# A change to a kernel

A Trainium2 kernel in raw Bass. Each change is traced through the code before it is run; then its result is given, and at the end why.

## The inputs

From the reference program:

~~~python
D_MODEL = 1024
BATCH = 1
SEQ = 512
DEPTH = 1
CTX_LEN = 256
GRID_W = 64
EXPAND = 2
D_INNER = EXPAND * D_MODEL
D_FOURIER = D_INNER // 4
FOURIER_GROUP = 64
N_FOURIER_GROUPS = D_FOURIER // FOURIER_GROUP
D_SSD = D_INNER - D_FOURIER
SSD_HEAD_DIM = 64
N_SSD_HEADS = D_SSD // SSD_HEAD_DIM
N_BC_GROUPS = 4
HEADS_PER_GROUP = N_SSD_HEADS // N_BC_GROUPS
D_STATE = 128
CONV_K = 3
CONV_CH = D_SSD + 2 * N_BC_GROUPS * D_STATE
CHUNK = 128
D_PROJ = 2 * D_FOURIER + D_SSD + CONV_CH + 2 * N_SSD_HEADS
PROJ_SPLITS = (D_FOURIER, 2 * D_FOURIER, 2 * D_FOURIER + D_SSD, 2 * D_FOURIER + D_SSD + CONV_CH)
EPS = 1e-6
DEPTH_2 = 2
HEAD_DIM = 64
HG_HEADS = 4
HG_WIDTH = HG_HEADS * HEAD_DIM
HG_CHUNK = 64
ATT_HEADS = 8
ATT_KV_HEADS = 2
ATT_WIDTH = ATT_HEADS * HEAD_DIM
ATT_KV_WIDTH = ATT_KV_HEADS * HEAD_DIM
WINDOW = 128
ROPE_THETA = 10000.0
SG_GROUPS = 4
SG_WIDTH = SG_GROUPS * HEAD_DIM
SG_CHUNK = 128
MIX_WIDTH = HG_WIDTH + ATT_WIDTH + SG_WIDTH
D_FF = 2816
N_NORMS = 8
def setup_inputs(seed=0):
    out = dict(first_inputs(seed))
    for name, value in second_inputs(seed + 1).items():
        if name != "x":
            out[name + "_2"] = value
    return out
def setup_inputs(seed=0):
    import zlib
    import numpy as np
    out = dict(_drawn_inputs(seed))
    spreads = {}
    factors = {'ctx': 8.0,
     'c_ctx': 8.0,
     'conv_b': 4.689,
     'd_skip': 4.04,
     'ssd_norm_w': 2.971,
     'b_fourier': 24.215,
     'attn_sinks_2': 8.0,
     'sg_ln_gain_2': 3.16,
     'hgrn_norm_gain_2': 3.584}
    for name, (base, spread) in spreads.items():
        noise = np.random.default_rng([zlib.crc32(name.encode()), seed]).standard_normal(out[name].shape)
        drawn = base * np.exp(spread * noise) if base else spread * noise
        out[name] = __import__('jax').numpy.asarray(drawn.astype(out[name].dtype))
    for name, factor in factors.items():
        out[name] = (out[name] * factor).astype(out[name].dtype)
    return out
~~~

## The kernel

This version passes the check below. Parts that the changes do not touch are left out, as marked.

~~~python
from contextlib import ExitStack
import numpy as np
import concourse.bass as bass
from concourse import mybir
F32 = mybir.dt.float32
F32R = mybir.dt.float32r
I32 = mybir.dt.int32
U8 = mybir.dt.uint8
ALU = mybir.AluOpType
ACT = mybir.ActivationFunctionType
AX = mybir.AxisListType
P = 128
SEQ = 512
# ... lines 14 to 67 left out
    bank, earlier, last, ring = [], [], {}, 0
# ... lines 69 to 92 left out
    def done(self, name, *keys, bank_of=None):
        s = self.sem(name)
        self.n[name] += 1
        for key in keys:
            assert (name, key) not in self.values, (name, key)
            self.values[name, key] = self.n[name]
        if bank_of is not None:
            self.freed[bank_of] = (name, self.n[name])
        return s, 1
    def after(self, name, key):
        if self.counted is None:
            return self.sem(name), 1
        return self.sem(name), self.counted[0][name, key]
# ... lines 106 to 110 left out
LEVELS = [1, 2, 4, 8, 16, 32, 64]
# ... lines 112 to 116 left out
def fixed_tables():
# ... lines 118 to 129 left out
    levels = np.zeros((P, len(LEVELS) + 1, P), np.float32)
    levels[:, 0] = p == f
    for n, b in enumerate(LEVELS):
        levels[:, n + 1] = (p // (2 * b) == f // (2 * b)) & (p % (2 * b) < b) & (f % (2 * b) >= b)
# ... lines 134 to 144 left out
    return table, levels.reshape(P, -1), dft_c, np.ascontiguousarray(dft_t.reshape(P, -1))
# ... lines 146 to 151 left out
def build(nc, a, out, counted, stages):
# ... lines 153 to 155 left out
    with ctx:
        ev = Events(nc, ctx, counted)
        done, after, bank_free = ev.done, ev.after, ev.bank_free
        base = -(-nc.sbuf_base // 32) * 32
        def at(name, offset, shape, dt=F32):
            return nc.alloc_sbuf_tensor_at(name, [P, *shape], dt, offset=base + offset)
        def loads(*names):
            return {n: ctx.enter_context(nc.semaphore(f"loaded_{n}")) for n in names}
        KB = 1024
# ... lines 165 to 172 left out
        DYN = CONST + 15 * KB
        table = at("table", CONST, [C_COLS])
        masks = at("masks", CONST + 5 * KB, [len(LEVELS) + 1, P], U8)
# ... lines 176 to 178 left out
        masks_f = at("masks_f", DYN + 28 * KB, [len(LEVELS) + 1, P])
        par2 = at("par2", CONST + 6 * KB, [DEPTH, P2_COLS])
        lower = at("lower", CONST + 6 * KB + 640, [DEPTH, 2, 2])
        small = at("small", CONST + 6 * KB + 704, [80])
        cos_t = at("cos_t", CONST + 7 * KB, [SEQ])
        sin_t = at("sin_t", CONST + 9 * KB, [SEQ])
        inv_rms = at("inv_rms", CONST + 11 * KB, [SEQ])
        sq_sum = at("sq_sum", CONST + 13 * KB, [SEQ])
        tmp = [at(f"tmp{i}", DYN + 88 * KB + 2 * KB * i, [SEQ]) for i in range(3)]
        SM = DYN + 94 * KB
        act_hi = at("act_hi", DYN, [FT, SEQ], F32R)
        act_lo = at("act_lo", DYN + 44 * KB, [FT, SEQ], F32R)
        y_dyn = at("y_dyn", DYN, [KT, SEQ])
        z = at("z", DYN, [IN_T, SEQ])
        mixpar = at("mixpar", DYN + 36 * KB, [M2_COLS])
        MX = DYN + 39 * KB
        gate_b = at("gate_b", MX, [2, SEQ])
        key_k = at("key_k", MX + 4 * KB, [2, SEQ])
        diff = at("diff", MX + 8 * KB, [2, SEQ])
        q_dec = at("q_dec", MX + 12 * KB, [2, SEQ])
        k_dec = at("k_dec", MX + 16 * KB, [2, SEQ])
        hg_att = at("hg_att", MX + 20 * KB, [4, SEQ])
        k_tok = at("k_tok", MX + 28 * KB, [2, 4, P])
        v_tok = at("v_tok", MX + 32 * KB, [2, 4, P])
        state = at("state", MX + 36 * KB, [3, 2, P])
        tot = at("tot", MX + 48 * KB, [2, 4])
        e_tot = at("e_tot", MX + 48 * KB + 32, [2, 4])
        hg_o = at("hg_o", MX + 40 * KB, [2, SEQ])
        va_tok = at("va_tok", MX, [4, P])
        scores = [at(f"scores{i}", MX + 2 * KB * (8 + i), [2, 2 * P]) for i in range(3)]
        probs_t = [at(f"probs_t{i}", MX + 2 * KB * (3 + i), [2, 2, P]) for i in range(2)]
        mask_r = at("mask_r", MX + 22 * KB, [2 * P], F32R)
        ident_r = at("ident_r", MX + 23 * KB, [P], F32R)
        stat = [at(f"stat{i}", MX + 14 * KB + 64 * i, [7, 2]) for i in range(3)]
        ln_sq = at("ln_sq", MX + 44 * KB, [2, SEQ])
        sg_tok = ln_sq[:, :, :].rearrange("p g (n f) -> p (g n) f", f=2 * P)
        sg_w = at("sg_w", SM, [4, P])
        ctx_raw = at("ctx_raw", DYN + 56 * KB, [KT, CTX])
        ctx_hi = at("ctx_hi", DYN + 40 * KB, [KT, CTX], F32R)
        ctx_lo = at("ctx_lo", DYN + 48 * KB, [KT, CTX], F32R)
        x_sq = at("x_sq", DYN, [KT, SEQ])
        ctx_sq = at("ctx_sq", DYN + 16 * KB, [KT, CTX])
        x_scaled = at("x_scaled", DYN, [KT, SEQ])
        ctx_scaled = at("ctx_scaled", DYN + 64 * KB, [KT, CTX])
        x_tok = at("x_tok", DYN, [4, D_SSD])
        b_x = at("b_x", DYN + 24 * KB, [4, SEQ])
        c_x = at("c_x", DYN + 32 * KB, [4, SEQ])
        dt = [None, at("dt1", 91 * KB, [SEQ + CTX]), at("dt2", DYN + 91 * KB, [SEQ + CTX]), at("dt3", DYN + 88 * KB, [SEQ + CTX])]
        dt_raw = at("dt_raw", 88 * KB, [SEQ + CTX])
        ctx_tok = at("ctx_tok", DYN + 64 * KB, [2, D_SSD])
        ctx_b_tok = at("ctx_b_tok", DYN + 76 * KB, [2, 4 * P])
        conv = [at(f"conv{i}", DYN + (80 + 3 * i) * KB, [SEQ + CTX]) for i in range(2)]
        ctx_weighted = [at(f"ctx_weighted{i}", DYN + (80 + 3 * i) * KB, [2, GC]) for i in range(2)]
        cum = at("cum", CONST + 7 * KB, [SEQ + CTX])
# ... lines 233 to 281 left out
        bank = [banks[:, i] for i in range(8)]
# ... lines 283 to 397 left out
        def _(act):
# ... lines 399 to 449 left out
            def log_and_exp():
                act.preload_act_table_set("natural_log_exp_and_others")
            def inverse_root(*sums):
                for key, n, src, dst in sums:
                    act.wait_ge(*after("summed", key))
                    act.activation(dst, src, ACT.Ln, scale=1.0 / n, bias=eps).then_inc(*done("log", key))
                for key, n, src, dst in sums:
                    act.wait_ge(*after("log", key))
                    act.activation(dst, dst, ACT.Exp, scale=-0.5).then_inc(*done("inverse", key))
            def y_out(stage, q, k, y):
                log_and_exp()
# ... lines 461 to 471 left out
            def hgrn_gates(layer):
                act.wait_ge(*after("z", (layer, 3)))
                act.activation(gate_b[:, :, :], z[:, 2:4], ACT.Sigmoid)
                act.activation(key_k[:, :, :], z[:, 2:4], ACT.Sigmoid, scale=-1.0).then_inc(*done("hg_act", ("hg_sig", layer)))
            def hgrn_logs(layer):
                log_and_exp()
                act.wait_ge(*after("hg_step", ("hg_ln_in", layer)))
                act.activation(diff[:, :, :], diff[:, :, :], ACT.Ln)
                act.activation(q_dec[:, :, :], q_dec[:, :, :], ACT.Ln).then_inc(*done("hg_act", ("hg_ln", layer)))
            def hgrn_decays(layer, n):
                b = LEVELS[n - 1]
                act.wait_ge(*after("hg_diff", (layer, n)))
                d = diff[:, :, :].rearrange("p g (r s) -> p (g r) s", s=2 * b)
                act.activation(d[:, :, b:2 * b], d[:, :, b:2 * b], ACT.Exp)
                act.activation(d[:, :, 0:b], d[:, :, 0:b], ACT.Exp, scale=-1.0)\
                    .then_inc(*done("hg_exp", (layer, n)))
            def hgrn_chunk_decays(layer):
                act.wait_ge(*after("hg_diff", (layer, "end")))
                act.activation(diff[:, :, :], diff[:, :, :], ACT.Exp)
                act.activation(e_tot[:, :, :], tot[:, :, :], ACT.Exp)
                act.activation(gate_b[:, :, :], gate_b[:, :, :], ACT.Exp).then_inc(*done("hg_exp", (layer, "end")))
            def hgrn_tokens(layer):
                for g in range(2):
                    for name, b, tok in (("hg_kt", 4 + g, k_tok), ("hg_vt", 6 + g, v_tok)):
                        act.wait_ge(*after(name, (layer, g)))
                        act.activation(tok[:, g], bank[b].rearrange("p (n f) -> p n f", f=P), ACT.Copy)\
                            .then_inc(*done(name + "ok", (layer, g)))
            def hgrn_out(layer):
                for g in range(2):
                    act.wait_ge(*after("hg_o", (layer, g)))
                    act.activation(hg_o[:, g], bank[6 + g], ACT.Copy).then_inc(*done("hg_act", ("hg_o_copied", (layer, g))))
# ... lines 503 to 510 stand in the diff
                    mix_high(layer, g, hg_o[:, g])
            def attention(layer):
                act.activation(ident_r[:], ident, ACT.Copy)
                act.activation(mask_r[:], table[:, C_AMASK:C_AMASK + 2 * P], ACT.Copy, scale=1.0 / SCALE)\
                    .then_inc(*done("att_exp", (layer, "mask")))
                act.wait_ge(*after("att_vt", layer))
                act.activation(va_tok[:, :, :], mix_bank[1][:].rearrange("p (n f) -> p n f", f=P), ACT.Copy)\
                    .then_inc(*done("att_vtok", layer))
                def exps(i):
                    w0 = P if i % 4 == 0 else 0
                    st, sc = stat[i % 3], scores[i % 3]
                    act.wait_ge(*after("att_shift", (layer, i)))
                    if i >= 3:
                        act.wait_ge(*after("att_turned", (layer, i - 3)))
                    for e in range(2):
                        act.activation(sc[:, e, w0:], bank[2 * (i % 2) + e][:, w0:2 * P], ACT.Exp, bias=st[:, 1, e:e + 1],
                                       scale=SCALE, accum_out=st[:, 3, e:e + 1])
                    act.activation(st[:, 4], st[:, 2], ACT.Exp).then_inc(*done("att_exp", (layer, i)))
                def turned(i):
                    k0 = 1 if i % 4 == 0 else 0
                    act.wait_ge(*after("att_turned", (layer, i)))
                    act.activation(probs_t[i % 2][:, :, k0:], turn_bank[i % 2][:].rearrange(
                        "p (e k f) -> p e k f", e=2, f=P)[:, :, k0:], ACT.Copy).then_inc(*done("att_pt", (layer, i)))
                def heads_out(t):
                    act.wait_ge(*after("att_o", (layer, t)))
                    mix_high(layer, 4 + t, mix_bank[t % 2][:])
                for i in range(16 + 2):
                    if i < 16:
# ... lines 539 to 549 stand in the diff
                act.activation(ln_sq[:, :, :], z[:, 10:12], ACT.Square).then_inc(*done("sg_act", ("ln_sq", layer)))
            def gating_tokens(layer):
                for g in range(2):
                    act.wait_ge(*after("sg_pe", ("sg_vt", (layer, g))))
                    act.activation(sg_tok[:, :, g * P:(g + 1) * P], acc[2 + g][:].rearrange("p (n f) -> p n f", f=P),
                                   ACT.Copy).then_inc(*done("sg_act", ("sg_tok", (layer, g))))
            def gating_high(layer):
                for g in range(2):
                    act.wait_ge(*after("mix_out", (layer, 2 + g)))
                    mix_high(layer, 2 + g, z[:, 8 + g])
            def first_block_act():
                act.dma_start(par1[:, :], a["par1"]).then_inc(ld["par1"], 16)
                load_tables()
                act.dma_start(h[:, :, :], a["x"].rearrange("p (k t) -> p k t", t=SEQ)).then_inc(ld["h"], 16)
                act.dma_start(ctx_raw[:, :, :], a["ctx"].rearrange("p (k t) -> p k t", t=CTX)).then_inc(ld["ctx"], 16)
                act.dma_start(dft_c[:, :], a["dft_c"]).then_inc(ld["dft_c"], 16)
                act.wait_ge(ld["par1"], 16)
                act.activation(c_silu[:, :, :], par1[:, P1_C:P1_C + 2 * KT].rearrange("p (k c) -> p k c", c=2), ACT.Silu)\
                    .then_inc(*done("c_silu", 0))
                act.wait_ge(*after("c_silu", 0))
                act.activation(c_parts[:, :, 0:2], c_silu[:, :, :], ACT.Copy).then_inc(*done("c_silu", "high"))
                log_and_exp()
                def ada_high(u):
# ... lines 573 to 600 left out
                inverse_root(("x", D, norm_bank[:], inv_rms[:]), ("ctx", D, mix_bank[0][:, 0:CTX], sq_sum[:, 0:CTX]))
# ... lines 602 to 661 left out
                for v in range(-6, HEADS):
# ... lines 663 to 691 left out
                    if v in SUM_SLOTS:
                        gs = SUM_SLOTS.index(v)
                        inverse_root((("ssd", gs), 3 * P, bank[3], tmp[0][:]))
                    if g < GROUPS and j == 5:
                        act.wait_ge(*after("zs", 3 * g + 2))
                        act.activation(zs[:, 3 * g:3 * g + 3], zs[:, 3 * g:3 * g + 3], ACT.Silu).then_inc(*done("zs_silu", g))
                        log_and_exp()
                group_squares(GROUPS - 1)
                high_parts(units_at("out1", 0) + SLOTS)
                for t in range(KT, MIX_T):
                    if t == MIX_T - 3:
                        inverse_root((("ssd", GROUPS - 1), 3 * P, bank[3], tmp[0][:]))
                    mix1_high_part(t)
                act.dma_start(h[:, :, :], a["x"].rearrange("p (k t) -> p k t", t=SEQ)).then_inc(ld["x_again"], 16)
                for m in range(KT):
# ... lines 707 to 709 left out
                    if m == 3:
                        turn_angles()
                        log_and_exp()
# ... lines 713 to 742 left out
            def step_sizes():
                log_and_exp()
# ... lines 745 to 805 left out
            for layer in range(DEPTH):
                for s in range(4):
                    q = (layer, s)
                    if s == 3:
                        act.dma_start(ple_raw[:, :, :], a["ple"][layer].rearrange("p (k t) -> p k t", t=SEQ))\
                            .then_inc(ld[f"ple{layer}"], 16)
                    norm_in(q, par2[:, layer, P2_NORM + 16 * s:P2_NORM + 16 * s + KT])
                    high_parts(units_to(q) + SLOTS + 3)
                    inverse_root((("pre", q), D, norm_bank[:], inv_rms[:]))
                    high_parts(units_to(q) + SLOTS + 4)
                    if s in (0, 2):
                        gu = ("gu", layer, s // 2)
                        for j in range(FT):
                            tile_ready(gu, 2 * j + 1, KT)
                            act.wait_ge(*after("gate_scaled", (q, j)))
                            act.activation(tmp[0][:], tmp[0][:], ACT.Silu).then_inc(*done("silu", (q, j)))
                            act.wait_ge(*after("act_formed", (q, j)))
                            act.activation(act_hi[:, j], tmp[1][:], ACT.Copy).then_inc(*done("act_high", (q, j)))
                            if j == 0:
                                high_parts(units_to(q) + SLOTS + 5)
                        y_out(("down", layer, s // 2), q, FT, y_over_x)
                    elif s == 1:
                        act.dma_start(mixpar[:, :], a["mixpar"][layer]).then_inc(ld[f"mix{layer}"], 16)
                        def projected(m):
                            tile_ready(("in2", layer), m, KT)
                        for m in range(4):
                            projected(m)
# ... lines 833 to 857 stand in the diff
                        for m in range(KT):
                            tile_ready(("gate", layer), m, KT)
                            if m == 3:
                                act.wait_ge(ld[f"ple{layer}"], 16)
                                act.activation(ple_hi[:, :, :], ple_raw[:, :, :], ACT.Copy)\
                                    .then_inc(*done("ple_high", layer))
                            act.wait_ge(*after("gate2_scaled", (layer, m)))
                            act.activation(y_dyn[:, m], tmp[m % 2][:], ACT.Sigmoid)\
                                .then_inc(*done("gate2", (layer, m)))
                        log_and_exp()
                        for m in range(KT):
                            tile_ready(("proj", layer), m, PLE_T)
                            act.wait_ge(*after("y_formed", (q, m)))
                            squares("y_sq", q, m, y_dyn[:, m])
                        inverse_halves(("post", q))
            high_parts(units)
        @block.vector
        def _(v):
            def sq_add(name, q, k):
                if k == KT - 1 and name != "h_sq":
                    return
                v.wait_ge(*after(name, (q, k)))
                if 0 < k < KT - (name != "h_sq"):
# ... lines 881 to 915 left out
            def hgrn_clear(layer):
                v.memset(hg_att[:, :, :], 0.0)
                v.memset(k_dec[:, :, :], 0.0)
                v.memset(state[:, :, :, :], 0.0).then_inc(*done("hg_step", ("hg_cleared", layer)))
            def hgrn_gates(layer):
                v.wait_ge(*after("hg_act", ("hg_sig", layer)))
                for g in range(2):
                    floor, rest = lower[:, layer, g, 0:1], lower[:, layer, g, 1:2]
                    v.tensor_scalar(key_k[:, g], key_k[:, g], rest, None, ALU.mult)
                    v.tensor_scalar(gate_b[:, g], gate_b[:, g], rest, floor, ALU.mult, ALU.add)\
                        .then_inc(*done("hg_step", ("hg_gate", (layer, g))))
                v.wait_ge(*after("hg_step", ("hg_gate", (layer, 1))))
                v.tensor_scalar(diff[:, :, :], gate_b[:, :, :], 2.0 ** -60, None, ALU.max)
                v.tensor_scalar(q_dec[:, :, :], gate_b[:, :, :], 2.0 ** 60, 1.0, ALU.mult, ALU.min)\
                    .then_inc(*done("hg_step", ("hg_ln_in", layer)))
            def hgrn_cumulate(layer):
                v.wait_ge(*after("hg_act", ("hg_ln", layer)))
                v.tensor_tensor(diff[:, :, :], diff[:, :, :], q_dec[:, :, :], ALU.add)\
                    .then_inc(*done("hg_step", ("hg_log", layer)))
                v.wait_ge(*after("hg_step", ("hg_log", layer)))
                for g in range(2):
                    for n in range(4):
                        c = slice(n * P, (n + 1) * P)
                        v.tensor_tensor_scan(gate_b[:, g, c], diff[:, g, c], diff[:, g, c], 0.0,
                                             ALU.add, ALU.bypass).then_inc(*done("hg_cum", (layer, g, n)))
                v.wait_ge(*after("hg_cum", (layer, 1, 3)))
                b4 = gate_b[:, :, :].rearrange("p g (n f) -> p g n f", f=P)
                v.tensor_copy(tot[:, :, :], b4[:, :, :, P - 1]).then_inc(*done("hg_step", ("hg_tot", layer)))
                hgrn_diffs(layer, 1)
            def hgrn_diffs(layer, n):
                b = LEVELS[n - 1]
                src = gate_b[:, :, :].rearrange("p g (r s) -> p (g r) s", s=2 * b)
                dst = diff[:, :, :].rearrange("p g (r s) -> p (g r) s", s=2 * b)
                v.tensor_tensor(dst, src, src[:, :, b - 1:b].broadcast_to([P, SEQ // b, 2 * b]), ALU.subtract)\
                    .then_inc(*done("hg_diff", (layer, n)))
            def hgrn_masked(layer, n):
                v.wait_ge(*after("hg_scores", (layer, n)))
                if n:
                    v.wait_ge(*after("hg_masked", (layer, n - 1, 3)))
                else:
                    v.wait_ge(*after("hg_step", ("hg_cleared", layer)))
                m = masks[:, n].unsqueeze(1).broadcast_to([P, 4, P])
                for e in range(4):
                    v.copy_predicated(hg_att[:, e].rearrange("p (n f) -> p n f", f=P), m,
                                      bank[4 + e].rearrange("p (n f) -> p n f", f=P))\
# ... lines 961 to 970 stand in the diff
                qd, kd = halves(q_dec[:, :, :]), halves(k_dec[:, :, :])
                v.tensor_tensor(qd[:, :, b:], qs[:, :, b:], d[:, :, b:], ALU.mult)
                v.tensor_tensor(kd[:, :, 0:b], ks[:, :, 0:b], d[:, :, 0:b], ALU.mult)\
                    .then_inc(*done("hg_dec", (layer, n)))
                v.wait_ge(*after("hg_dec", (layer, n)))
                if n < len(LEVELS):
                    hgrn_diffs(layer, n + 1)
                else:
                    v.tensor_tensor(diff[:, :, :].rearrange("p g (n f) -> p (g n) f", f=P),
# ... lines 980 to 986 stand in the diff
                v.tensor_tensor(k_dec[:, :, :], key_k[:, :, :], diff[:, :, :], ALU.mult)
                v.tensor_tensor(q_dec[:, :, :], z[:, 0:2], gate_b[:, :, :], ALU.mult)\
                    .then_inc(*done("hg_dec", (layer, "end")))
                hgrn_masked(layer, len(LEVELS))
            def hgrn_states(layer):
                for g in range(2):
                    v.wait_ge(*after("hg_kv", (layer, g)))
                    for n in range(3):
                        for e in range(2):
                            s = slice(64 * e, 64 * e + 64)
                            kv = bank[4 + g][s, n * P + 64 * e:n * P + 64 * e + 64]
                            if n == 0:
                                v.tensor_copy(state[s, 0, g, s], kv).then_inc(*done("hg_state", (layer, g, n, e)))
                            else:
                                v.wait_ge(*after("hg_state", (layer, g, n - 1, e)))
                                v.scalar_tensor_tensor(state[s, n, g, s], state[s, n - 1, g, s],
                                                       e_tot[s, g, n:n + 1], kv, ALU.mult, ALU.add)\
                                    .then_inc(*done("hg_state", (layer, g, n, e)))
            def hgrn_out(layer):
                for g in range(2):
                    v.wait_ge(*after("inverse", (layer, "hg", g)))
                    v.wait_ge(*after("hg_act", ("hg_o_copied", (layer, g))))
                    v.tensor_tensor(hg_o[:, g], hg_o[:, g], k_dec[:, g], ALU.mult)\
                        .then_inc(*done("hg_step", ("hg_normed", (layer, g))))
                    if g == 0:
                        v.wait_ge(*after("hg_act", ("hg_out_gate", layer)))
                    v.wait_ge(*after("hg_step", ("hg_normed", (layer, g))))
                    v.scalar_tensor_tensor(hg_o[:, g], hg_o[:, g], par2[:, layer, P2_HG:P2_HG + 1], z[:, 6 + g],
                                           ALU.mult, ALU.mult).then_inc(*done("mix_out", (layer, g)))
            def attention(layer):
                def rotate(i):
                    zi = z[:, 12 if i == 0 else 13 + i]
                    v.wait_ge(*after("att_rot", (layer, i)))
                    if i:
                        v.wait_ge(*after("att_roped", (layer, i - 1)))
                    v.tensor_tensor(tmp[0][:], zi, cos_t[:], ALU.mult)
                    v.tensor_tensor(tmp[1][:], rot_bank[i], sin_t[:], ALU.mult)\
                        .then_inc(*done("att_roped", ("att_rot_terms", (layer, i))))
                    v.wait_ge(*after("att_roped", ("att_rot_terms", (layer, i))))
                    v.tensor_tensor(zi, tmp[0][:], tmp[1][:], ALU.add).then_inc(*done("att_roped", (layer, i)))
                def shifts(i):
                    t, w0 = i // 4, P if i % 4 == 0 else 0
                    st = stat[i % 3]
                    sink = par2[:, layer, P2_SINK + 2 * t:P2_SINK + 2 * t + 2]
                    v.wait_ge(*after("att_scores", (layer, i)))
                    if i >= 3:
                        v.wait_ge(*after("att_turned", (layer, i - 3)))
                    v.tensor_reduce(st[:, 0], banks[:, 2 * (i % 2):2 * (i % 2) + 2, w0:2 * P], AX.X, ALU.max)\
                        .then_inc(*done("att_shift", ("att_max", (layer, i))))
                    v.wait_ge(*after("att_shift", ("att_max", (layer, i))))
                    v.scalar_tensor_tensor(st[:, 1], st[:, 0], -SCALE, sink, ALU.mult, ALU.min)\
                        .then_inc(*done("att_shift", ("att_max2", (layer, i))))
                    v.wait_ge(*after("att_shift", ("att_max2", (layer, i))))
                    v.tensor_tensor(st[:, 2], st[:, 1], sink, ALU.subtract).then_inc(*done("att_shift", (layer, i)))
                def probabilities(i):
                    st = stat[i % 3]
                    v.wait_ge(*after("att_exp", (layer, i)))
                    v.tensor_tensor(st[:, 5], st[:, 3], st[:, 4], ALU.add).then_inc(*done("att_probs", ("att_den", (layer, i))))
                    v.wait_ge(*after("att_probs", ("att_den", (layer, i))))
                    v.reciprocal(st[:, 6], st[:, 5]).then_inc(*done("att_probs", (layer, i)))
                rotate(0)
                rotate(1)
                for i in range(16 + 3):
                    if i < 16:
                        shifts(i)
                    if i < 3:
# ... lines 1053 to 1058 stand in the diff
                        mix_low(layer, 4 + (i - 6) // 4, mix_bank[(i - 6) // 4 % 2][:])
            def gating_center(layer):
                v.wait_ge(*after("sg_pe", ("ln_mean", layer)))
                v.scalar_tensor_tensor(z[:, 10:12], acc[2][:].unsqueeze(1).broadcast_to([P, 2, SEQ]), -1.0 / (2 * P),
                                       z[:, 10:12], ALU.mult, ALU.add).then_inc(*done("sg_step", ("ln_x", layer)))
            def gating_scale(layer):
                v.wait_ge(ld[f"mix{layer}"], 16)
                tri = table[:, C_TRI:C_TRI + P].unsqueeze(1).broadcast_to([P, 4, P])
                v.tensor_tensor(sg_w[:, :, :], mixpar[:, M2_SGW:M2_COLS].rearrange("p (g t) -> p g t", t=P), tri,
                                ALU.mult).then_inc(*done("sg_step", ("sg_w", layer)))
                v.wait_ge(*after("inverse", (layer, "ln")))
                for g in range(2):
                    v.scalar_tensor_tensor(z[:, 10 + g], z[:, 10 + g], par2[:, layer, P2_LN + g:P2_LN + g + 1], tmp[2][:],
                                           ALU.mult, ALU.mult).then_inc(*done("sg_step", ("ln_out", (layer, g))))
            def gating_out(layer):
                for g in range(2):
                    v.wait_ge(*after("sg_pe", ("sg_mixed", (layer, g))))
                    bias = mixpar[:, M2_SGB + g * P:M2_SGB + (g + 1) * P].unsqueeze(1).broadcast_to([P, 4, P])
                    v.tensor_tensor(z[:, 10 + g].rearrange("p (n f) -> p n f", f=P),
                                    acc[2 + g][:].rearrange("p (n f) -> p n f", f=P), bias, ALU.add)\
                        .then_inc(*done("sg_step", ("sg_biased", (layer, g))))
                    v.wait_ge(*after("sg_step", ("sg_biased", (layer, g))))
                    v.tensor_tensor(z[:, 8 + g], z[:, 8 + g], z[:, 10 + g], ALU.mult)\
# ... lines 1082 to 1424 left out
            for layer in range(DEPTH):
                for s in range(4):
# ... lines 1427 to 1442 left out
                            v.wait_ge(*after("product", (gu, 2 * j + 1)))
                            v.tensor_tensor(tmp[2][:], acc[acc_of[t + 1]][:], inv_rms[:], ALU.mult)\
                                .then_inc(*done("up_scaled", (q, j), bank_of=t + 1))
                            v.wait_ge(*after("up_scaled", (q, j)))
                            v.wait_ge(*after("silu", (q, j)))
                            v.tensor_tensor(tmp[1][:], tmp[0][:], tmp[2][:], ALU.mult)\
                                .then_inc(*done("act_formed", (q, j)))
                            v.wait_ge(*after("act_high", (q, j)))
                            v.tensor_tensor(act_lo[:, j], tmp[1][:], act_hi[:, j].bitcast(F32), ALU.subtract)\
                                .then_inc(*done("act_low", (q, j)))
                        for m in range(KT):
                            sq_add("y_sq", q, m)
                    elif s == 1:
                        def projected(m):
                            t = first_tile["in2", layer] + m
                            v.wait_ge(*after("product", (("in2", layer), m)))
                            v.tensor_tensor(z[:, m], acc[acc_of[t]][:], inv_rms[:], ALU.mult)\
                                .then_inc(*done("z", (layer, m), bank_of=t))
                        for m in range(4):
                            projected(m)
                        hgrn_gates(layer)
                        projected(4)
                        hgrn_cumulate(layer)
# ... lines 1466 to 1482 stand in the diff
                            sq_add("y_sq", q, m)
                    else:
                        for m in range(KT):
                            t = first_tile["gate", layer] + m
                            v.wait_ge(*after("product", (("gate", layer), m)))
                            if m >= 2:
                                v.wait_ge(*after("gate2", (layer, m - 2)))
                            v.tensor_tensor(tmp[m % 2][:], acc[acc_of[t]][:], inv_rms[:], ALU.mult)\
                                .then_inc(*done("gate2_scaled", (layer, m), bank_of=t))
                            if m == 4:
                                v.wait_ge(*after("ple_high", layer))
                                v.tensor_tensor(ple_lo[:, :, :], ple_raw[:, :, :], ple_hi[:, :, :].bitcast(F32),
                                                ALU.subtract).then_inc(*done("ple_low", layer))
                        for m in range(KT):
                            t = first_tile["proj", layer] + m
                            v.wait_ge(*after("product", (("proj", layer), m)))
                            v.wait_ge(*after("gate2", (layer, m)))
                            v.tensor_tensor(y_dyn[:, m], y_dyn[:, m], acc[acc_of[t]][:], ALU.mult)\
                                .then_inc(*done("y_formed", (q, m), bank_of=t))
                            if m:
                                sq_add("y_sq", q, m - 1)
                        sq_add("y_sq", q, KT - 1)
# ... lines 1505 to 1507 left out
        def _(pe):
# ... lines 1509 to 1576 left out
                    for e, s in enumerate(halves):
                        pe.matmul(bank[4 + e][:, 0:HALF], ones, sq_sum[:, s], start=True, stop=False)
                    for e, s in enumerate(halves):
                        pe.wait_ge(*after(name, (q, KT - 1, e)))
                        pe.matmul(bank[4 + e][:, 0:HALF], ones, tmp[1 + (KT - 1) % 2][:, s], start=False, stop=True)\
                            .then_inc(*done("summed", (key, e)))
            def turn(dst, src):
                for n in range(4):
                    mm = pe.transpose(dst[:, n * P:(n + 1) * P], src[:, n * P:(n + 1) * P], ident)
                return mm
            def hgrn_scores(layer, n):
                if n == 0:
                    pe.wait_ge(*after("hg_step", ("hg_gate", (layer, 1))))
                    pe.wait_ge(*after("z", (layer, LEADS)))
                else:
                    pe.wait_ge(*after("hg_dec", (layer, n)))
                    pe.wait_ge(*after("hg_masked", (layer, n - 1, 3)))
                qs, ks = (z[:, 0:2], key_k[:, :, :]) if n == 0 else (q_dec[:, :, :], k_dec[:, :, :])
                for g in range(2):
                    for c in range(4):
                        cs = slice(c * P, (c + 1) * P)
                        for e in range(2):
                            s = slice(64 * e, 64 * e + 64)
# ... lines 1600 to 1608 stand in the diff
                    for g in range(2):
                        turn(bank[4 + g], k_dec[:, g]).then_inc(*done("hg_kt", (layer, g)))
                        turn(bank[6 + g], z[:, 4 + g]).then_inc(*done("hg_vt", (layer, g)))
                elif m == 6 + levels:
                    for g in range(2):
                        pe.wait_ge(*after("hg_ktok", (layer, g)))
                        pe.wait_ge(*after("hg_vtok", (layer, g)))
                        for n in range(3):
                            mm = pe.matmul(bank[4 + g][:, n * P:(n + 1) * P], k_tok[:, g, n], v_tok[:, g, n],
                                           start=True, stop=True)
                        mm.then_inc(*done("hg_kv", (layer, g)))
                elif m == 7 + levels:
                    for g in range(2):
                        pe.wait_ge(*after("hg_state", (layer, g, 2, 1)))
                        for n in range(4):
                            cs = slice(n * P, (n + 1) * P)
                            if n:
                                pe.matmul(bank[6 + g][:, cs], state[:, n - 1, g], q_dec[:, g, cs], start=True,
                                          stop=False, skip_group_check=True)
                            for e in range(2):
                                s = slice(64 * e, 64 * e + 64)
                                mm = pe.matmul(bank[6 + g][s, cs], v_tok[:, g, n, s], hg_att[:, 2 * g + e, cs],
                                               start=(n == 0), stop=True, skip_group_check=True)
                        mm.then_inc(*done("hg_o", (layer, g)))
                elif m == 8 + levels:
                    for g in range(2):
                        sum_features((layer, "hg", g), after("hg_act", ("hg_o_sq", (layer, g))), bank[4 + g], [diff[:, g]], blk64)
            def attention(layer):
                for i in range(5):
# ... lines 1638 to 1641 left out
                    elif i == 2:
                        pe.wait_ge(*after("inverse", (layer, "hg", 1)))
                    elif i == 4:
                        pe.wait_ge(*after("hg_act", ("hg_o_copied", (layer, 1))))
# ... lines 1646 to 2077 left out
~~~

## The check

Each version is built for the chip and then run in the instruction-level simulator with its race detector on. The run must end, and the outputs must be finite and agree with the reference within bounds. A version can fail by a data race, a semaphore race, a deadlock, NaN or inf, wrong values, a read of memory that it has not written, or a refusal by the build. The simulator fills memory that was never written with NaN and refuses most reads of bytes that still belong to an earlier tile.

## Change 1, to the kernel above

~~~diff
--- before.py
+++ after.py
@@ -503,8 +503,6 @@
                     act.activation(diff[:, g], bank[6 + g], ACT.Square).then_inc(*done("hg_act", ("hg_o_sq", (layer, g))))
             def hgrn_norm(layer):
                 inverse_root(*(((layer, "hg", g), 64, bank[4 + g], k_dec[:, g]) for g in range(2)))
-                act.activation(z[:, 6:8], z[:, 6:8], ACT.Sigmoid).then_inc(*done("hg_act", ("hg_out_gate", layer)))
-                log_and_exp()
             def hgrn_high(layer):
                 for g in range(2):
                     act.wait_ge(*after("mix_out", (layer, g)))
@@ -539,11 +537,14 @@
                         exps(i)
                     if 1 <= i <= 16:
                         turned(i - 1)
+                    if i == 2:
+                        hgrn_high(layer)
                     if i >= 5 and (i - 5) % 4 == 0:
                         heads_out((i - 5) // 4)
             def gating_gelu(layer):
                 act.wait_ge(*after("z", (layer, 11)))
                 act.activation(z[:, 8:12], z[:, 8:12], ACT.Gelu_apprx_tanh).then_inc(*done("sg_act", ("gelu", layer)))
+                act.activation(z[:, 6:8], z[:, 6:8], ACT.Sigmoid).then_inc(*done("hg_act", ("hg_out_gate", layer)))
                 log_and_exp()
             def gating_squares(layer):
                 act.wait_ge(*after("sg_step", ("ln_x", layer)))
@@ -833,25 +834,28 @@
                         hgrn_gates(layer)
                         projected(4)
                         hgrn_logs(layer)
-                        for n in range(1, len(LEVELS) + 1):
+                        hgrn_decays(layer, 1)
+                        projected(5)
+                        for n in range(2, len(LEVELS)):
+                            projected(4 + n)
                             hgrn_decays(layer, n)
-                            projected(4 + n)
-                        hgrn_chunk_decays(layer)
+                        projected(11)
                         gating_gelu(layer)
+                        hgrn_decays(layer, len(LEVELS))
                         projected(12)
                         gating_squares(layer)
                         projected(13)
-                        hgrn_tokens(layer)
+                        hgrn_chunk_decays(layer)
                         inverse_root(((layer, "ln"), 2 * P, acc[3][:], tmp[2][:]))
                         projected(14)
+                        hgrn_tokens(layer)
                         projected(15)
-                        hgrn_out(layer)
                         gating_tokens(layer)
                         projected(16)
+                        hgrn_out(layer)
+                        projected(17)
                         hgrn_norm(layer)
-                        projected(17)
                         gating_high(layer)
-                        hgrn_high(layer)
                         attention(layer)
                         y_out(("out2", layer), q, KT, y_dyn)
                     else:
@@ -961,10 +965,10 @@
                         .then_inc(*done("hg_masked", (layer, n, e)))
             def hgrn_level(layer, n):
                 b = LEVELS[n - 1]
-                if n == 1:
-                    v.wait_ge(*after("hg_step", ("hg_cleared", layer)))
+                hgrn_masked(layer, n - 1)
+                if n == len(LEVELS):
+                    gating_center(layer)
                 v.wait_ge(*after("hg_exp", (layer, n)))
-                v.wait_ge(*after("hg_scores", (layer, n - 1)))
                 def halves(x):
                     return x.rearrange("p g (r s) -> p (g r) s", s=2 * b)
                 d, qs, ks = halves(diff[:, :, :]), halves(z[:, 0:2]), halves(key_k[:, :, :])
@@ -980,7 +984,6 @@
                                     tot[:, :, :].rearrange("p g n -> p (g n)").unsqueeze(2).broadcast_to([P, 8, P]),
                                     gate_b[:, :, :].rearrange("p g (n f) -> p (g n) f", f=P), ALU.subtract)\
                         .then_inc(*done("hg_diff", (layer, "end")))
-                hgrn_masked(layer, n - 1)
             def hgrn_chunk(layer):
                 v.wait_ge(*after("hg_exp", (layer, "end")))
                 v.wait_ge(*after("hg_scores", (layer, len(LEVELS))))
@@ -1053,6 +1056,8 @@
                         rotate(2 + i)
                     if 1 <= i <= 16:
                         probabilities(i - 1)
+                    if i == 1:
+                        hgrn_out(layer)
                     if 3 <= i < 7:
                         mix_low(layer, i - 3, hg_o[:, i - 3] if i < 5 else z[:, 8 + i - 5])
                     if i >= 6 and (i - 6) % 4 == 0:
@@ -1466,17 +1471,16 @@
                         projected(5)
                         for n in range(1, len(LEVELS) + 1):
                             hgrn_level(layer, n)
-                            projected(5 + n)
+                            if n == 1:
+                                projected(6)
+                            projected(6 + n)
                         hgrn_chunk(layer)
-                        gating_center(layer)
-                        projected(13)
+                        projected(14)
                         gating_scale(layer)
-                        projected(14)
+                        projected(15)
                         hgrn_states(layer)
-                        projected(15)
                         projected(16)
                         gating_out(layer)
-                        hgrn_out(layer)
                         projected(17)
                         attention(layer)
                         for m in range(KT):
@@ -1600,9 +1604,9 @@
                             mm = pe.matmul(bank[4 + 2 * g + e][:, cs], ks[s, g, cs], qs[s, g, cs], start=True, stop=True)
                 mm.then_inc(*done("hg_scores", (layer, n)))
             def hgrn_step(layer, m):
-                levels = len(LEVELS) + 1
-                if 5 <= m < 5 + levels:
-                    hgrn_scores(layer, m - 5)
+                levels = len(LEVELS) + 2
+                if m == 5 or 6 < m < 5 + levels:
+                    hgrn_scores(layer, 0 if m == 5 else m - 6)
                 elif m == 5 + levels:
                     pe.wait_ge(*after("hg_dec", (layer, "end")))
                     pe.wait_ge(*after("hg_masked", (layer, len(LEVELS), 3)))
~~~

### Trace

1. The hunks, in order.
   - ACT `hgrn_norm`: drops the Sigmoid of `z[:, 6:8]` (`hg_out_gate`) and a table preload.
   - ACT `attention`: `hgrn_high(layer)` is called at loop trip i == 2.
   - ACT `gating_gelu`: gains the Sigmoid of `z[:, 6:8]`, incrementing `hg_act`.
   - ACT main sequence: `hgrn_decays`, `hgrn_chunk_decays`, `hgrn_tokens`, `hgrn_out`, `hgrn_norm` shift against `projected(m)`; `hgrn_high` leaves the place before `attention`.
   - Vector `hgrn_level`: `hgrn_masked(layer, n - 1)` moves to the top, `gating_center` runs inside level 7, and two explicit waits go.
   - Vector `attention`: `hgrn_out(layer)` runs at i == 1, touching `hg_o`, `k_dec`, `z[:, 6 + g]`.
   - Vector main sequence: one more `projected` before the later levels; `gating_center` and `hgrn_out` leave it.
   - PE `hgrn_step`: `levels` goes from 8 to 9 and m == 6 does nothing; banks 4 to 7.

2. PE slots. `len(LEVELS)` is 7. m = 5 gives scores 0; m = 7..13 satisfies `6 < m < 14` and gives scores 1..7. That is eight score sets, the same number as before. The turns are at m = 14, `hg_kv` at 15, `hg_o` at 16 and the sums at 17. The consumers name `projected(17)`, so a tile 17 exists. The PE caller is left out.

3. Does the vector engine meet these slots in a workable order? It runs level 1 after `projected(5)`, then tiles 6 and 7, level 2, tile 8, level 3, and so on: level n ≥ 2 runs after tile 5 + n. Level n waits for scores n-1 in slot 5 + n. Before, level n ran after tile 4 + n and waited for slot 4 + n, so the distance is equal. Level 7 follows tile 12 and waits for scores 6 in slot 12. The chunk step follows tile 13 and waits for scores 7 in slot 13. Then slot 14 waits for `("hg_dec", (layer, "end"))` and the last mask, both issued before `projected(14)`. No cycle appears here.

4. Are the two removed waits still present? `hgrn_masked(layer, n - 1)` begins with `v.wait_ge(*after("hg_scores", (layer, n)))`, evaluated at n-1. For index 0 it also waits for `hg_cleared`, which covers the memsets of `hg_att` and `k_dec`. Both waits precede the writes of `q_dec` and `k_dec`. PE's `hg_masked` wait protects banks 4 to 7. Closed.

5. Could `gating_center` inside level 7 deadlock? It waits for `ln_mean`, which needs the gelu. ACT does tiles up to 10 and decays 6, then tile 11 and the gelu, and only then decays 7. The gelu needs `z` 11, which the vector engine wrote before level 7. The centre still falls between tiles 12 and 13, as before. The PE line that issues `ln_mean` is left out. ACT's `gating_squares` after tile 12 waits for `ln_x`, which the vector engine issues before `hg_dec` 7, so those two do not wait on each other.

6. ACT's later order. `hgrn_chunk_decays` waits for `hg_diff` "end" from level 7 and is placed after tile 13, whose vector write follows level 7. The vector chunk step before tile 14 waits for `hg_exp` "end"; ACT reaches that without needing tile 14. `hgrn_tokens` after tile 14 meets slot 14; `hgrn_out` after tile 16 meets slot 16; `hgrn_norm` after tile 17 meets slot 17. `hgrn_states` after tile 15 meets `hg_kv` in slot 15. These agree.

7. The moved Sigmoid. `z[:, 6:8]` was written before `z` 11 on the same in-order vector queue, and the wait on `z` 11 covers it. The next shown reader is `hgrn_out`, which waits for `hg_out_gate` at g == 0. `hg_act` is incremented only by ACT in the printed lines, so a changed count is recorded in program order. Closed.

8. Does deferring the vector `hgrn_out` leave its operands alive? It reads `k_dec[:, g]`, which holds the inverse roots from `inverse_root(*(((layer, "hg", g), 64, bank[4 + g], k_dec[:, g]) for g in range(2)))`. `k_dec` is at MX + 16 KB, shape [2, 512] fp32: 4 KB, so g = 0 occupies MX + 16..18 KB and g = 1 occupies MX + 18..20 KB. `hg_o` is at MX + 40..44 KB and meets no attention buffer. Among the attention buffers are `scores[i]` at `MX + 2 * KB * (8 + i)`, each [2, 256] fp32 = 2 KB: `scores0` is MX + 16..18 KB and `scores1` is MX + 18..20 KB. They coincide with the two halves of `k_dec`.

9. Who writes `scores0` and `scores1`, and when? ACT `exps(i)` writes `sc[:, e, w0:]` after `act.wait_ge(*after("att_shift", (layer, i)))`; the `att_turned` wait begins only at i >= 3. Vector trips by hand:
   - i = 0: `shifts(0)`, `rotate(2)`.
   - i = 1: `shifts(1)`, `rotate(3)`, `probabilities(0)`, then `hgrn_out(layer)`.

   `probabilities(0)` waits for `att_exp` (layer, 0), so `exps(0)` has completed before `hgrn_out`. With w0 = 128 it has overwritten columns 128..255 and 384..511 of `k_dec[:, 0]`. The g = 0 multiply therefore reads exponentials in place of inverse roots on half its tokens. That access is ordered after `exps(0)`, and the values are wrong.

10. Is the g = 1 half ordered? `exps(1)` has w0 = 0 and writes all 2 KB of `scores1`, the bytes of `k_dec[:, 1]`. Its only waits are `att_shift` (layer, 1), incremented by `shifts(1)`, which stands before `hgrn_out` on the vector queue, and ACT's own order. Nothing makes `exps(1)` wait for the multiply. In the other direction, `hgrn_out` at g = 1 waits for `inverse`, `hg_o_copied` and `hg_normed`. Of ACT's work, `probabilities(0)` waits only for `att_exp` 0, and `probabilities(1)`, which would wait for `att_exp` 1, comes a trip later. `rotate(3)` waits for a PE rotation that precedes the score work and not for `exps(1)`. So an ACT write and a vector read of the same SBUF bytes have no order between them. The Trainium skill's overview states that the engines run in parallel, synchronise only through semaphores, and that unsynced concurrent access to the same memory is a real hazard.

11. Did the old placement avoid this? There `hgrn_out` preceded `attention`, so `att_shift` 0 and 1 were issued after both reads of `k_dec`. The move removed that ordering.

12. The moved `hgrn_high`. ACT at i = 2 waits for `mix_out` (layer, 0) and (layer, 1), issued by the vector engine at i = 1. Of ACT's loop trips, the vector engine there needs only trip 0, for `att_exp` 0. No cycle. This wait comes after `exps(1)` and `exps(2)`, so it does not protect `k_dec`.

13. Weighing. The score schedule, waits and semaphores line up as far as printed. The fault is `k_dec` outlived by its reuse as `scores0` and `scores1`. The unordered pair, ACT `exps(1)` against the vector multiply at g = 1, exists on every schedule and should be reported during the run. The ordered corruption at g = 0 would appear only when the outputs are compared. The forecast is a data race, with wrong values as the fallback.

Verdict before the run: it fails with a data race (chance of passing: 4 in 100).

### Result

The version read memory that it had not written, or went out of bounds.

~~~text
RuntimeError: Attempt to read data for sbuf tensor k_dec_81 (id: 38) accessed memory that's potentially conflicting with
  - scores0_90 (line 161, 
~~~

## Trying a fix

Steps 8 and 9 found it: `k_dec_81` is the tensor read by the deferred `hgrn_out`; `scores0_90`, to which line 161 belongs, already owns part of its first half. The cut message stops there. Step 10's `scores1` needs the same cure: inverse roots in `k_tok`, unused after `hg_kv`.

~~~diff
--- before.py
+++ after.py
@@ -200,4 +200,5 @@
         hg_att = at("hg_att", MX + 20 * KB, [4, SEQ])
         k_tok = at("k_tok", MX + 28 * KB, [2, 4, P])
+        hg_inv = k_tok[:, :, :, :].rearrange("p g n f -> p g (n f)")
         v_tok = at("v_tok", MX + 32 * KB, [2, 4, P])
         state = at("state", MX + 36 * KB, [3, 2, P])
@@ -503,5 +504,5 @@
                     act.activation(diff[:, g], bank[6 + g], ACT.Square).then_inc(*done("hg_act", ("hg_o_sq", (layer, g))))
             def hgrn_norm(layer):
-                inverse_root(*(((layer, "hg", g), 64, bank[4 + g], k_dec[:, g]) for g in range(2)))
+                inverse_root(*(((layer, "hg", g), 64, bank[4 + g], hg_inv[:, g]) for g in range(2)))
             def hgrn_high(layer):
                 for g in range(2):
@@ -1010,5 +1011,5 @@
                     v.wait_ge(*after("inverse", (layer, "hg", g)))
                     v.wait_ge(*after("hg_act", ("hg_o_copied", (layer, g))))
-                    v.tensor_tensor(hg_o[:, g], hg_o[:, g], k_dec[:, g], ALU.mult)\
+                    v.tensor_tensor(hg_o[:, g], hg_o[:, g], hg_inv[:, g], ALU.mult)\
                         .then_inc(*done("hg_step", ("hg_normed", (layer, g))))
                     if g == 0:
~~~

The roots now occupy MX + 28 to 32 KB, which no printed attention tile touches. PE reads `k_tok` for `hg_kv` before the sums that `inverse_root` waits for, so the new write is ordered, and no semaphore count or space total changes. A left-out tile over these bytes, or a second fault in the moved schedule later in attention, remains possible; both look less likely than a pass. Chance of passing: 85 in 100.

The patched version passed the check.

The run confirms that the deferred multiply can run at i == 1 once the roots lie at `MX + 28 * KB`; the patched version was not run on a chip. The patch cures the fault, since `hg_inv` meets neither `scores0` nor `scores1`. It gives up no overlap and no line of the change, and adds no wait. The three edits were run together only.

## Why change 1 failed

The rule that decides the case is the check's own: most reads of bytes that belong to another tile are refused. The overlap follows from the printed offsets. Before the change, `hgrn_out` stood ahead of `attention` on the Vector queue, and `exps(i)` waited for `att_shift`, so both reads came first. A chip would be harmed as well: the same addresses give exponentials in place of inverse roots.

The trace in hindsight. Step 13 went wrong. The last sentence of step 9 is true of the addresses, but it leaves out that the simulator refuses the read. Steps 8 and 9 had the exact pair, but step 13 said the g = 0 corruption "would appear only when the outputs are compared". The check states that the simulator refuses most such reads. The loop `for g in range(2)` issues the g = 0 multiply first, and step 9 had shown `exps(0)` ordered before it, so this read fails on every schedule and before the g = 1 multiply. Both facts were printed.

Step 10's race between `exps(1)` and the g = 1 multiply was not run to a report. Its remark that the rotation precedes the score work rests on PE lines left out, so the missing order is unproven there. The patched version does not have this pair, because `hg_inv` does not overlap `scores1`.

To carry over. When a consumer moves past the start of a phase whose buffers are placed at fixed offsets, compare its operands' bytes with that phase's buffers. For most reads, an overwrite through another tile, ordered before the read, is refused at the read by this simulator, so it is not left to the output comparison.
